# A change to a kernel

A Trainium2 kernel in Tile. Each change is traced through the code before it is run; then its result is given, and at the end why.

## The inputs

From the reference program:

~~~python
D_MODEL = 1024
BATCH = 1
SEQ = 256
DEPTH = 2
N_MIXERS = 2
N_RET = (DEPTH + 1) // 2
N_LRU = DEPTH // 2
RET_HEADS = D_MODEL // 256
RET_DK = 256
RET_DV = 2 * RET_DK
RET_QK_W = RET_HEADS * RET_DK
RET_V_W = RET_HEADS * RET_DV
RET_CHUNK = 128
ROPE_BASE = 10000.0
LRU_WIDTH = 1536
LRU_BLOCK = 256
LRU_BLOCKS = LRU_WIDTH // LRU_BLOCK
LRU_CONV = 4
LRU_C = 8.0
D_FF = ((8 * D_MODEL // 3 + 255) // 256) * 256
NORM_EPS = 1e-6
DEPTH_2 = 1
GRID_W = 64
CTX_LEN = 256
D_MIX = D_MODEL
HEAD_DIM = 64
RW_W = D_MIX // 4
RW_H = RW_W // HEAD_DIM
RW_DH = HEAD_DIM
RW_LW = 64
RW_LA = 64
RW_LG = 128
NA_W = D_MIX // 2
NA_H = NA_W // HEAD_DIM
NA_KR = 8
NA_KC = 16
SC_W = D_MIX - RW_W - NA_W
SC_K = 3
PEER_H = 8
PEER_NKEYS = 128
PEER_N = PEER_NKEYS * PEER_NKEYS
PEER_DQ = 256
PEER_TOPK = 16
PEER_CHUNK = 128
GN_EPS = 64e-5
NEG_INF = -1e30
IN_SPLITS = (RW_W, RW_W, RW_W, 2 * RW_LW, 2 * RW_LA, RW_LG, NA_W, NA_W, NA_W, SC_W, SC_W, SC_W)
D_IN = sum(IN_SPLITS)
def setup_inputs(seed=0):
    out = dict(first_inputs(seed))
    for name, value in second_inputs(seed + 1).items():
        if name != "x":
            out[name + "_2"] = value
    return out
def setup_inputs(seed=0):
    import zlib
    import numpy as np
    out = dict(_drawn_inputs(seed))
    spreads = {}
    factors = {'lru_gate_b': 8.0,
     'ctx_2': 4.643,
     'ada_b_2': 5.884,
     'norm1_g_2': 8.0,
     'norm2_g_2': 22.01,
     'rw_w_up_2': 64.0,
     'rw_a0_2': 200.0,
     'rw_a_up_2': 37.682,
     'rw_k_k_2': 200.0,
     'rw_k_a_2': 200.0,
     'rw_lnx_g_2': 200.0,
     'na_rpb_2': 200.0,
     'peer_q_w_2': 2.994,
     'peer_sub_keys_2': 3.002,
     'peer_u_2': 3.339,
     'peer_v_2': 2.968,
     'final_g_2': 22.529,
     'c_ctx_2': 2.94,
     'rw_w0_2': 8.0}
    for name, (base, spread) in spreads.items():
        noise = np.random.default_rng([zlib.crc32(name.encode()), seed]).standard_normal(out[name].shape)
        drawn = base * np.exp(spread * noise) if base else spread * noise
        out[name] = jnp.asarray(drawn.astype(out[name].dtype))
    for name, factor in factors.items():
        out[name] = (out[name] * factor).astype(out[name].dtype)
    return out
~~~

## The kernel

This version passes the check below. Parts that the changes do not touch are left out, as marked.

~~~python
import numpy as np
from contextlib import ExitStack
import concourse.bass as bass
import concourse.tile as tile
from concourse import mybir
F32 = mybir.dt.float32
F32R = mybir.dt.float32r
BF = mybir.dt.bfloat16
I32 = mybir.dt.int32
U32 = mybir.dt.uint32
AF = mybir.ActivationFunctionType
OP = mybir.AluOpType
AX = mybir.AxisListType
PSUM = bass.MemoryType.PSUM
# ... lines 15 to 29 left out
def layout(inp):
# ... lines 31 to 33 left out
    o["ctx"] = g["ctx_2"][0]
# ... lines 35 to 57 left out
    for n, s in zip("r k v w a g q K V b c x".split(), (256, 256, 256, 128, 128, 128, 512, 512, 512, 256, 256, 256)):
# ... lines 59 to 81 left out
    for name, a in [("conv_w", cols(g["lru_conv_w"][0])), ("conv_b", cols(g["lru_conv_b"][0])),
# ... lines 83 to 88 left out
        p.append(a)
# ... lines 90 to 120 left out
class Weights:
# ... lines 122 to 133 left out
    def make(self, i):
# ... lines 135 to 138 left out
        pool = k.wpools[i % len(k.wpools)]
        hi = pool.tile([128, 1024], F32R, name="whi")
        lo = pool.tile([128, 1024], F32R, name="wlo")
        nc.scalar.activation(hi, st, AF.Copy)
        nc.vector.tensor_tensor(lo, st, hi.bitcast(F32), OP.subtract)
        self.tiles[i] = (hi, lo)
class Kernel:
    def __init__(self, tc, I, out, dbg=None):
        self.tc, self.nc, self.I, self.out, self.dbg = tc, tc.nc, I, out, dbg or {}
# ... lines 148 to 153 stand in the diff
    def rsqrt(self, src, scale, eps, n=1):
        nc, sm = self.nc, self.sm
        v = sm.tile([128, n], F32, name="nv")
        h = sm.tile([128, n], F32, name="nh")
        y = sm.tile([128, n], F32, name="ny")
        a = sm.tile([128, n], F32, name="na")
        i = sm.tile([128, n], I32, name="ni")
        nc.vector.tensor_scalar(v, src, scale, eps, OP.mult, OP.add)
        nc.vector.tensor_scalar(h, v, -0.5, None, OP.mult)
        nc.vector.tensor_scalar(i, v.bitcast(I32), 1, None, OP.logical_shift_right)
        nc.vector.tensor_scalar(y.bitcast(I32), i, -1.0, float(0x5f3759df), OP.mult, OP.add)
        for _ in range(3):
            if n == 1:
                nc.vector.scalar_tensor_tensor(a, y, y, h, OP.mult, OP.mult)
            else:
                nc.vector.tensor_tensor(a, y, y, OP.mult)
                nc.vector.tensor_tensor(a, a, h, OP.mult)
            nc.vector.scalar_tensor_tensor(y, a, 1.5, y, OP.add, OP.mult)
        return y
    def rstd(self, parts):
# ... lines 174 to 188 stand in the diff
    def split(self, src, hi, lo):
        self.nc.scalar.activation(hi, src, AF.Copy)
        self.nc.vector.tensor_tensor(lo, src, hi.bitcast(F32), OP.subtract)
    def mm3(self, out, xh, xl, wh, wl, first, last):
        mm = self.nc.tensor.matmul
        mm(out, xh, wh, start=first, stop=False)
        mm(out, xh, wl, start=False, stop=False)
        mm(out, xl, wh, start=False, stop=last)
    def grow(self, i):
# ... lines 198 to 200 left out
    def norm_T(self, t, g):
        nc = self.nc
        r = self.rstd(self.halves(self.x[t]))
        for h in range(2):
            s = slice(h * 512, h * 512 + 512)
            xn = self.wk.tile([128, 512], F32, name="T0")
# ... lines 207 to 209 left out
            self.split(p, self.xh[:, h * 4:h * 4 + 4, ts], self.xl[:, h * 4:h * 4 + 4, ts])
    def in_chunk(self, t, ps, q, ci, nb=512):
# ... lines 212 to 218 left out
    def out_chunk(self, t, i, n, ci, ah, al, done):
        wh, wl = self.W.get(ci)
        if i == 0:
            self.po[t] = [self.acc.tile([128, 512], F32, name="acc") for _ in range(2)]
        for h in range(2):
            s = slice(h * 512, h * 512 + 512)
            self.mm3(self.po[t][h], ah, al, wh[:, s], wl[:, s], i == 0, i == n - 1)
        if i == n - 1:
            done(t, self.po[t])
    def residual(self, g):
        def done(t, po):
            nc = self.nc
            r = self.rstd(po)
            for h in range(2):
                s = slice(h * 512, h * 512 + 512)
                m = self.wk.tile([128, 512], F32, name="T1")
                nc.vector.scalar_tensor_tensor(m, po[h], r, g[:, s], OP.mult, OP.mult)
# ... lines 236 to 250 left out
    def retention(self):
        nc, I, wk = self.nc, self.I, self.wk
        ci, co = self.W.add(I["w_ret_in"]), self.W.add(I["w_ret_out"])
        st = {}
        def in_step(t, i):
# ... lines 256 to 262 left out
            if q == 0:
                st[t] = self.acc.tile([128, 512], F32, name="acc")
# ... lines 265 to 267 left out
        def qk(t, h, ps):
            p = ps.rearrange("p (a b) -> p a b", b=128)
            a = wk.tile([128, 4, 128], F32, name="T1")
            b = wk.tile([128, 4, 128], F32, name="T2")
# ... lines 272 to 276 left out
            pt = self.transpose4(o.rearrange("p a b -> p (a b)"), 4)
            st["qk", t, h] = self.act.tile([128, 4, 128], F32, name="Q")
            nc.scalar.activation(st["qk", t, h], pt, AF.Copy)
        def val(t, h, ps):
            st["v", t, h] = self.act.tile([128, 512], F32, name="Q")
            nc.scalar.activation(st["v", t, h], ps, AF.Copy)
        def gate(t, h, ps):
            sg = wk.tile([128, 512], F32, name="T1")
            nc.scalar.activation(sg, ps, AF.Silu)
            sc = self.pt.tile([128, 4, 128], F32, name="pt")
# ... lines 287 to 290 left out
            pT = wk.tile([128, 2, 128], F32, name="T2")
            nc.vector.tensor_tensor(pT[:, :t + 1], sc[:, :t + 1], self.dec[:, h, 1 - t:2], OP.mult)
            po = self.acc.tile([128, 512], F32, name="acc")
            for j in range(t + 1):
                nc.tensor.matmul(po, pT[:, j, :], st["v", j, h], start=j == 0, stop=j == t)
            bs = self.sm.tile([128, 6], F32, name="bs")
            mv = self.sm.tile([128, 2], F32, name="mv")
            nc.vector.bn_stats(bs, po)
# ... lines 299 to 301 left out
            nc.vector.tensor_scalar(o, po, mv[:, 0:1], r, OP.subtract, OP.mult)
# ... lines 303 to 305 left out
            self.split(p, oh[:, 4 * h:4 * h + 4, :], ol[:, 4 * h:4 * h + 4, :])
# ... lines 307 to 311 left out
    def ffn(self, l):
        nc, I, wk = self.nc, self.I, self.wk
        ci, co = self.W.add(I[f"w_ffn_in{l}"]), self.W.add(I[f"w_ffn_out{l}"])
        st = {}
        def in_step(t, i):
# ... lines 317 to 322 left out
            if q == 0:
                st[t] = self.acc.tile([128, 512], F32, name="acc")
            self.in_chunk(t, st[t], q, ci[i])
            if q == 3:
                p = st.pop(t)
                s = wk.tile([128, 256], F32, name="T1")
                h = wk.tile([128, 256], F32, name="T2")
                nc.scalar.activation(s, p[:, :256], AF.Silu)
                nc.vector.tensor_tensor(h, s, p[:, 256:], OP.mult)
                pt = self.transpose4(h, 2)
                hh, hl = st["h", t]
                self.split(pt, hh[:, 2 * b:2 * b + 2, :], hl[:, 2 * b:2 * b + 2, :])
# ... lines 335 to 339 left out
    def lru_params(self):
# ... lines 341 to 343 left out
        m, e, s, s2, acc, rc = t("m"), t("e"), t("s"), t("s2"), t("acc"), t("rc")
# ... lines 345 to 351 left out
        nc.vector.memset(acc, 1.0 / 19)
        for n in (17, 15, 13, 11, 9, 7, 5, 3, 1):
            nc.vector.tensor_tensor(acc, acc, s2, OP.mult)
            nc.vector.tensor_scalar(acc, acc, 1.0 / n, None, OP.add)
        nc.vector.tensor_tensor(acc, acc, s, OP.mult)
        nc.vector.tensor_scalar(m, m, 0.0, None, OP.max)
        nc.vector.scalar_tensor_tensor(acc, acc, 2.0, m, OP.mult, OP.add)
        nc.vector.tensor_scalar(acc, acc, -8.0, None, OP.mult)
        self.sp8 = acc
    def rglru(self):
        nc, I, wk = self.nc, self.I, self.wk
# ... lines 363 to 366 left out
        def in_step(t, i):
# ... lines 368 to 375 left out
            if q == 0:
                st[t] = self.acc.tile([128, 512], F32, name="acc")
# ... lines 378 to 380 left out
        def y_block(t, b, ps):
            y = wk.tile([128, 512], F32, name="T1")
# ... lines 383 to 385 left out
            nc.scalar.activation(yt, p, AF.Copy)
        def u_block(t, b, ps):
            u0 = wk.tile([128, 512], F32, name="T1")
            nc.scalar.activation(u0, ps, AF.Copy)
            p = self.transpose4(u0, 4)
            cs = slice(4 * b, 4 * b + 4)
            u = wk.tile([128, 4, 131], F32, name="T2")
            nc.vector.tensor_copy(u[:, :, 0:3], tail[:, cs])
            nc.scalar.activation(u[:, :, 3:131], p, AF.Copy)
            if t == 0:
                nc.vector.tensor_copy(tail[:, cs], u[:, :, 128:131])
# ... lines 397 to 404 left out
            for n2 in range(2):
                n = 2 * b + n2
                gw = []
                for g in range(2):
                    w = self.gwp.tile([128, 512], F32, name="gw")
                    nc.sync.dma_start(w, I["gate_w"][n, g])
                    gw.append(w.rearrange("p (k j) -> p k j", k=2))
                pg = self.acc.tile([128, 512], F32, name="acc").rearrange("p (a t) -> p a t", a=4)
# ... lines 413 to 423 left out
            nc.vector.tensor_tensor(r, r, self.sp8[:, cs, None].to_broadcast([128, 4, 128]), OP.mult)
            nc.scalar.activation(a, r, AF.Exp)
            nc.scalar.activation(s, r, AF.Tanh)
# ... lines 427 to 432 left out
            h = wk.tile([128, 4, 128], F32, name="T1")
# ... lines 434 to 436 left out
            if t == 0:
                nc.vector.tensor_copy(hlast[:, cs], h[:, :, 127])
            nc.vector.tensor_tensor(h, h, st.pop(("y", t, b)), OP.mult)
            hh, hl = st["h", t]
            self.split(h, hh[:, cs], hl[:, cs])
# ... lines 442 to 446 left out
    def first_block(self, es):
        nc, I, tc = self.nc, self.I, self.tc
        P = lambda **k: es.enter_context(tc.tile_pool(**k))
        self.gp = P(name="gp", bufs=2)
        self.wk = P(name="wk", bufs=2)
        self.act = P(name="act", bufs=1)
        cp = P(name="c1", bufs=1)
        self.gwp = P(name="gwp", bufs=2)
# ... lines 455 to 465 left out
        stop = self.dbg.get("stop", 9)
# ... lines 467 to 476 left out
    def norm_mod(self, t, src, s, b):
        nc = self.nc
        r = self.rstd(self.halves(src))
        ts = slice(t * 128, t * 128 + 128)
        for h in range(2):
            xn = self.wk.tile([128, 512], F32, name="T0")
            nc.vector.tensor_scalar(xn, src[:, h * 512:h * 512 + 512], r, None, OP.mult)
            p = self.transpose4(xn, 4)
            y = self.wk.tile([128, 4, 128], F32, name="T1")
# ... lines 486 to 488 left out
            self.split(y, self.xh[:, h * 4:h * 4 + 4, ts], self.xl[:, h * 4:h * 4 + 4, ts])
    def modulation(self, pool):
# ... lines 491 to 497 left out
        for b in range(48):
            w = pool.tile([128, D], F32, name="adaw", bufs=3)
            nc.sync.dma_start(w, I["ada"][b])
            for i, m in enumerate((self.mod, self.modc)):
                if i == 0 or b < 16:
                    j = pool.tile([128, D], BF, name="adaj", bufs=2)
# ... lines 504 to 509 left out
        for i, (m, n, o) in enumerate(((self.mod, "n1", 8), (self.modc, "n1", 8), (self.mod, "n2", 32))):
            s = self.con.tile([128, 8], F32, name=f"sc{i}")
            nc.vector.scalar_tensor_tensor(s, m[:, o:o + 8], 1.0, self.par(n, 0, 8), OP.add, OP.mult)
            self.sc.append(s)
    def mod_row(self, o, dst):
        nc = self.nc
        for h in range(2):
            ps = self.acc.tile([128, 512], F32, name="acc")
            for j in range(4):
                k = o + 4 * h + j
# ... lines 520 to 530 stand in the diff
            evac(n, ps)
    def rwkv(self, kt, vt, rt, lw, la, s0):
        nc, rw, I = self.nc, self.rw, self.I
        lat = rt is not None
        H64 = [slice(0, 64), slice(64, 128)]
        nt = 3 if lat else 2
        cht = rw.tile([128, 3, 2, 256], F32, name="cht")
        vv = rw.tile([128, 2, 2, 256], F32, name="vv")
        for t in range(2):
# ... lines 540 to 543 left out
            nc.vector.tensor_tensor(kk, kt[t], self.rows[:, 0:256], OP.mult)
# ... lines 545 to 549 left out
            for i, src in enumerate([kk, kt[t], rt[t] if lat else None][:nt]):
                p = self.transpose4(src, 2)
                nc.scalar.activation(cht[:, i, :, ts], p, AF.Copy)
            pv = self.acc.tile([128, 512], F32, name="acc")[:, :256]
            nc.tensor.matmul(pv, self.flip, vt[1 - t], start=True, stop=True)
            nc.scalar.activation(vv[:, t, 1], pv, AF.Copy)
            nc.scalar.activation(vv[:, t, 0], vt[t], AF.Copy)
# ... lines 557 to 561 left out
        for d in range(2):
            for i, src in enumerate((lw, la)):
                ps = self.acc.tile([128, 512], F32, name="acc").rearrange("p (a b) -> p a b", a=2)
                for hp in range(2):
                    nc.tensor.matmul(ps[:, hp, :], self.wup[H64[d], i * 256 + hp * 128:i * 256 + hp * 128 + 128],
                                     src[H64[d], :], start=True, stop=True)
# ... lines 568 to 584 left out
        rho = rw.tile([128, 2, 2, 256], F32, name="rho") if lat else None
        c8 = lambda x: x.rearrange("p h (c t) -> p h c t", c=8)
        for d in range(2):
# ... lines 588 to 599 left out
            if lat:
# ... lines 601 to 607 left out
        for t in range(2):
            for e in range(2):
                pa = self.acc.tile([128, 512], F32, name="acc")[:, :128].rearrange("p (j s) -> p j s", j=4)
                for j in range(4):
                    for c in range(4):
                        cs = slice(t * 128 + 32 * c, t * 128 + 32 * c + 32)
                        nc.tensor.matmul(pa[32 * c:32 * c + 32, j, :], al[H64[e], j // 2, j % 2, cs],
                                         be[H64[e], j // 2, j % 2, cs], start=True, stop=True)
                nc.scalar.activation(abc[:, t, 4 * e:4 * e + 4], pa, AF.Copy)
# ... lines 617 to 634 left out
        TT = rw.tile([128, 2, 8, 128], F32, name="TT")
# ... lines 636 to 640 left out
        for t in range(2):
            for src, dst in ((al, at), (be, bt), (ka, ktm)):
                pt = self.pt.tile([128, 4, 128], F32, name="pt")
                for j in range(4):
                    nc.tensor.transpose(pt[:, j], src[:, j // 2, j % 2, t * 128:t * 128 + 128], self.ident)
                nc.scalar.activation(dst[:, t], pt, AF.Copy)
        U = rw.tile([128, 2, 8, 64], F32, name="U")
        aM = rw.tile([128, 2, 4, 128], F32, name="cht")
        def masked(lhs, rhs, t, e, strict):
            ts = slice(t * 128, t * 128 + 128)
            pk = self.acc.tile([128, 512], F32, name="acc").rearrange("p (j t) -> p j t", j=4)
            for j in range(4):
                nc.tensor.matmul(pk[:, j], lhs[H64[e], j // 2, j % 2, ts], rhs[H64[e], j // 2, j % 2, ts], start=True, stop=True)
# ... lines 654 to 657 left out
        for t in range(2):
            pa = self.acc.tile([128, 512], F32, name="acc").rearrange("p (j t) -> p j t", j=4)
            for e in range(2):
                m = masked(ka, al, t, e, 1)
                p1 = self.acc.tile([128, 512], F32, name="acc")[:, :256].rearrange("p (j i) -> p j i", j=4)
# ... lines 663 to 665 left out
                nc.scalar.activation(m1, p1, AF.Copy)
                p2 = self.acc.tile([128, 512], F32, name="acc")[:, :256].rearrange("p (j i) -> p j i", j=4)
                for j in range(4):
                    nc.tensor.matmul(p2[:, j], TT[:, t, 4 * e + j], m1[:, j], start=True, stop=True)
                nc.scalar.activation(U[:, t, 4 * e:4 * e + 4], p2, AF.Copy)
                for j in range(4):
                    nc.tensor.matmul(pa[H64[e], j], at[:, t, j, e * 64:e * 64 + 64], TT[:, t, 4 * e + j], start=True, stop=True)
            nc.scalar.activation(aM[:, t], pa, AF.Copy)
        S = rw.tile([128, 9, 4, 64], F32, name="xs")
        if lat:
            nc.vector.tensor_copy(S[:, 0], s0)
        else:
            nc.vector.memset(S[:, 0], 0.0)
# ... lines 679 to 690 stand in the diff
            pS = self.acc.tile([128, 512], F32, name="acc")[:, :256].rearrange("p (j i) -> p j i", j=4)
            for e in range(2):
                for j in range(4):
                    nc.tensor.matmul(pS[H64[e], j], ktm[cs, t, j, e * 64:e * 64 + 64], vv[cs, t, j // 2, hcol(j, e)],
                                     start=j == 0, stop=False, skip_group_check=True)
            for e in range(2):
                for j in range(4):
                    nc.tensor.matmul(pS[H64[e], j], bt[cs, t, j, e * 64:e * 64 + 64], U[cs, t, 4 * e + j], start=False, stop=True,
                                     skip_group_check=True)
            nc.vector.tensor_tensor(S[:, k + 1], pS, wk, OP.mult)
            nc.vector.tensor_tensor(S[:, k + 1], S[:, k + 1], sw, OP.add)
        if not lat:
            nc.vector.tensor_copy(s0, S[:, 8])
            self.dump(s0, "s0")
            return
        yr = rw.tile([128, 2, 4, 64], F32, name="cht")
        y0 = rw.tile([128, 2, 4, 64], F32, name="TT")
        he = lambda x, e: x.rearrange("p (h e) i -> p h e i", e=2)[:, :, e]
        for t in range(2):
            for e in range(2):
                rk = masked(ka, rho, t, e, 0)
                rb = masked(be, rho, t, e, 0)
                py = self.acc.tile([128, 512], F32, name="acc")[:, :256].rearrange("p (j i) -> p j i", j=4)
                for j in range(4):
                    nc.tensor.matmul(py[:, j], rk[:, j], vv[:, t, j // 2, hcol(j, e)], start=j == 0, stop=False,
                                     skip_group_check=True)
                    nc.tensor.matmul(py[:, j], rb[:, j], U[:, t, 4 * e + j], start=False, stop=False, skip_group_check=True)
                    for c in range(4):
                        k = 4 * t + c
                        nc.tensor.matmul(py[32 * c:32 * c + 32, j], rho[H64[e], j // 2, j % 2, k * 32:k * 32 + 32],
                                         S[H64[e], k, j], start=False, stop=True, skip_group_check=True)
                nc.scalar.activation(he(y0[:, t], e), py[:, 0:2], AF.Copy)
                nc.scalar.activation(he(yr[:, t], e), py[:, 2:4], AF.Copy)
        for t in range(2):
            pf = self.acc.tile([128, 512], F32, name="acc")[:, :256]
# ... lines 726 to 732 stand in the diff
        bs = sm.tile([128, 4, 6], F32, name="bs4")
        mv = sm.tile([128, 4, 2], F32, name="mv4")
        for h in range(4):
            nc.vector.bn_stats(bs[:, h], y[:, h])
            nc.vector.bn_aggr(mv[:, h], bs[:, h])
        rs = self.rsqrt(mv[:, :, 1], 1.0, 64e-5, 4)
        b4 = lambda x: x[:, :, None].to_broadcast([128, 4, 64])
        v4 = lambda x: x.rearrange("p (h c) -> p h c", h=4)
        nc.vector.tensor_tensor(y, y, mv[:, :, 0:1].to_broadcast([128, 4, 64]), OP.subtract)
        nc.vector.tensor_tensor(y, y, b4(rs), OP.mult)
        nc.vector.tensor_tensor(y, y, v4(self.rows[:, 512:768]), OP.mult)
        q = rw.tile([128, 256], F32, name="r0", bufs=2)
        nc.vector.tensor_tensor(q, r, k, OP.mult)
        nc.vector.tensor_tensor(q, q, self.rows[:, 256:512], OP.mult)
        bo = sm.tile([128, 4], F32, name="bo")
        nc.vector.tensor_reduce(bo, v4(q), AX.X, OP.add)
        nc.vector.tensor_tensor(v4(q), v4(v), b4(bo), OP.mult)
        yf = y.rearrange("p h c -> p (h c)")
        nc.vector.tensor_tensor(yf, yf, q, OP.add)
        pg = self.acc.tile([128, 512], F32, name="acc")[:, :256]
        nc.tensor.matmul(pg, self.sgT[:, ts], self.wup[:, 512:768], start=True, stop=True)
        nc.vector.tensor_tensor(yf, yf, pg, OP.mult)
        p = self.transpose4(yf, 2)
        self.split(p, self.xh[:, 0:2, ts], self.xl[:, 0:2, ts])
    def attention(self, pool):
        nc, I = self.nc, self.I
# ... lines 759 to 788 stand in the diff
        z = self.bcx
        cx = self.rw.tile([128, 2, 258], F32, name="sy")
        nc.vector.memset(cx[:, :, 0:1], 0.0)
        nc.vector.memset(cx[:, :, 257:258], 0.0)
        nc.vector.tensor_tensor(cx[:, :, 1:257], z[:, 2:4], z[:, 4:6], OP.mult)
        o = self.rw.tile([128, 2, 256], F32, name="sx")
        for j in range(2):
            nc.vector.tensor_scalar(o[:, j], cx[:, j, 0:256], self.par("sc_w", j), None, OP.mult)
            for i in (1, 2):
                nc.vector.scalar_tensor_tensor(o[:, j], cx[:, j, i:i + 256], self.par("sc_w", 2 * i + j), o[:, j], OP.mult, OP.add)
        nc.vector.tensor_tensor(o, o, z[:, 0:2], OP.mult)
        self.split(o, self.xh[:, 6:8, :], self.xl[:, 6:8, :])
    def mixing(self):
        nc, I, tc = self.nc, self.I, self.tc
        with ExitStack() as es:
            P = lambda **k: es.enter_context(tc.tile_pool(**k))
            self.dram = P(name="dram", bufs=1, space=DRAM)
            self.rw = P(name="rw", bufs=1)
# ... lines 807 to 814 stand in the diff
            nc.scalar.dma_start(self.wup, I["w_up"])
            self.mask = mp.tile([128, 2, 128], F32, name="mask")
            nc.scalar.dma_start(self.mask.rearrange("p a b -> p (a b)"), I["k_mask"])
            self.kscan = mp.tile([128, 8, 33], F32, name="kscan")
# ... lines 819 to 831 stand in the diff
                nc.sync.dma_start(xc, I["ctx"][t * 128:t * 128 + 128])
                self.norm_mod(t, xc, self.sc[1], self.modc[:, 0:8])
            def c_step(t, i):
                b, q = divmod(i, 4)
                if q == 0:
                    st[t] = self.acc.tile([128, 512], F32, name="acc")
                self.in_chunk(t, st[t], q, c1[i])
                if q == 3:
                    nc.scalar.activation((ckv, self.Vc)[b][t], st.pop(t), AF.Copy)
# ... lines 841 to 850 stand in the diff
            v = [mp.tile([128, 256], F32, name=f"v{t}") for t in range(2)]
            self.qT = mp.tile([128, 4, 256], F32, name="qT")
            self.KT = mp.tile([128, 4, 256], F32, name="KT")
            self.bcx = self.rw.tile([128, 6, 256], F32, name="cht")
            self.sgT = mp.tile([128, 256], F32, name="sgT")
            lw, la = [mp.tile([128, 256], F32, name=n) for n in ("lw", "la")]
            def l_step(t, i):
                if i == 0:
                    self.norm_mod(t, self.x[t], self.sc[0], self.mod[:, 0:8])
                b, q = divmod(i, 4)
                if q == 0:
                    st[t] = self.acc.tile([128, 512], F32, name="acc")
# ... lines 863 to 866 left out
                if i in (3, 7):
                    nc.scalar.activation((rk, self.V)[b][t], st.pop(t), AF.Copy)
                elif i == 9:
                    nc.scalar.activation(v[t], st.pop(t)[:, :256], AF.Copy)
            self.step(10, l_step)
            self.flush(2)
            def l_evac(n, ps):
                if n == 0:
                    nc.scalar.activation(lw, ps, AF.Tanh)
                elif n == 1:
                    nc.scalar.activation(la, ps, AF.Copy)
                elif n < 6:
                    nc.scalar.activation(self.qT[:, n - 2], ps, AF.Copy, scale=0.125)
                elif n < 10:
                    nc.scalar.activation(self.KT[:, n - 6], ps, AF.Copy)
                elif n == 10:
# ... lines 883 to 892 stand in the diff
        if name in self.dbg.get("dump", {}):
            self.nc.sync.dma_start(self.dbg["dump"][name], ap)
    def peer(self):
        nc, I, tc = self.nc, self.I, self.tc
        with ExitStack() as es:
            P = lambda **k: es.enter_context(tc.tile_pool(**k))
            self.acc = P(name="acc3", bufs=5, space=PSUM)
            self.pt = P(name="pt3", bufs=3, space=PSUM)
            gp = P(name="gp3", bufs=1)
            tk = P(name="tk", bufs=1)
            io = gp.tile([128, 128], F32, name="iota")
            nc.gpsimd.iota(io, pattern=[[1, 128]], base=0, channel_multiplier=0, allow_small_or_imprecise_dtypes=True)
            i1T, i2T, gT = [gp.tile([128, 256], F32, name=n) for n in ("i1T", "i2T", "gT")]
            wo, wq = self.W.add(I["w_out2"]), self.W.add(I["w_pq"])
            st = {}
            with ExitStack() as e1:
                we = e1.enter_context(tc.tile_pool(name="we3", bufs=4, side="right"))
# ... lines 910 to 915 stand in the diff
                for j in range(4):
                    nc.scalar.dma_start(sk[:, j], I["subk"][j])
                def done(t, po):
                    for h in range(2):
                        s = slice(h * 512, h * 512 + 512)
                        m = self.wk.tile([128, 512], F32, name="T1")
                        nc.vector.tensor_tensor(m, po[h], g1[:, s], OP.mult)
                        nc.vector.tensor_tensor(self.x[t][:, s], self.x[t][:, s], m, OP.add)
# ... lines 924 to 926 left out
                def q_step(t, i):
# ... lines 928 to 932 left out
                    if q == 0:
                        st[t] = self.acc.tile([128, 512], F32, name="acc")
                    self.in_chunk(t, st[t], q, wq[i])
                    if q == 3:
                        qs = self.wk.tile([128, 512], F32, name="T2")
                        nc.scalar.activation(qs, st.pop(t), AF.Copy)
                        p = self.transpose4(qs, 4)
                        qT = self.wk.tile([128, 4, 128], F32, name="T3")
                        nc.scalar.activation(qT, p, AF.Copy)
                        ps = self.pt.tile([128, 4, 128], F32, name="pt")
                        for j in range(4):
                            nc.tensor.matmul(ps[:, j], qT[:, j], sk[:, b, j * 128:j * 128 + 128], start=True, stop=True)
                        s = self.wk.tile([128, 4, 128], F32, name="T0")
                        nc.scalar.activation(s, ps, AF.Copy)
                        for j in range(4):
                            self.top16(st["v", t][:, 4 * b + j], st["i", t][:, 4 * b + j], s[:, j])
                self.step(8, o_step)
                self.step(16, q_step)
                self.flush(4)
                for t in range(2):
# ... lines 953 to 958 stand in the diff
            with ExitStack() as e2:
# ... lines 960 to 965 stand in the diff
                        ps = self.acc.tile([128, 512], F32, name="acc").rearrange("p (a t) -> p a t", a=2)
                    for k in range(8):
                        s = slice(k * 128, k * 128 + 128)
# ... lines 969 to 974 stand in the diff
                        t = 4 * t4 + j
                        o2 = oh.tile([128, 128], F32, name="o2")
                        o1 = oh.tile([128, 128], F32, name="o1")
                        nc.gpsimd.tensor_scalar(o2, io, i2T[:, t:t + 1], None, OP.is_equal)
                        nc.vector.tensor_scalar(o1, io, i1T[:, t:t + 1], gT[:, t:t + 1], OP.is_equal, OP.mult)
# ... lines 980 to 985 stand in the diff
                        b = slice(c % 8, c % 8 + 2)
                        hh, hl = self.xh[:, b], self.xl[:, b]
                        self.split(gA[:, c:c + 2], hh, hl)
                    vh, vl = self.W.get(cv[c])
                    for t in range(2):
                        ts = slice(t * 128, t * 128 + 128)
# ... lines 992 to 997 stand in the diff
            self.mod_row(40, g2)
            fg = fp.tile([128, D], F32, name="fg")
            nc.scalar.dma_start(fg, bcast(I["final_g"]))
            for t in range(2):
                for h in range(2):
                    s = slice(h * 512, h * 512 + 512)
                    m = self.wk.tile([128, 512], F32, name="T1")
                    nc.vector.tensor_tensor(m, po[t][h], g2[:, s], OP.mult)
# ... lines 1006 to 1017 left out
    def route(self, t, tk, v, ix, io, i1T, i2T, gT):
# ... lines 1019 to 1030 left out
        for i, (op, arg) in enumerate(((OP.logical_shift_right, 4), (OP.bitwise_and, 15))):
# ... lines 1032 to 1042 left out
            res.append(r)
# ... lines 1044 to 1050 left out
        for src, dst in zip(res + [e], (i1T, i2T, gT)):
            p = self.transpose4(src.rearrange("p a b -> p (a b)"), 1)
            nc.scalar.activation(dst[:, ts], p[:, 0], AF.Copy)
    def run(self):
        nc, I, tc = self.nc, self.I, self.tc
        with ExitStack() as es:
            P = lambda **k: es.enter_context(tc.tile_pool(**k))
            self.con = P(name="con", bufs=1)
            self.sm = P(name="sm", bufs=3)
            self.wst = P(name="wst", bufs=3)
            self.wp = P(name="wp", bufs=3)
# ... lines 1062 to 1072 left out
            start, stop = self.dbg.get("start", 0), self.dbg.get("stop", 9)
            if start == 0:
                with ExitStack() as e1:
                    p = lambda **k: e1.enter_context(tc.tile_pool(**k))
                    self.acc = p(name="acc", bufs=5, space=PSUM)
                    self.pt = p(name="pt", bufs=3, space=PSUM)
                    self.we = p(name="we", bufs=4, side="right")
                    self.wpools = [self.we, self.wp, self.we, self.wp, self.we, self.wp, self.we]
                    with ExitStack() as e2:
                        self.first_block(e2)
# ... lines 1083 to 1088 stand in the diff
            else:
                for t in range(2):
                    nc.sync.dma_start(self.out[t * 128:t * 128 + 128], self.x[t])
def body(tc, I, out, dbg=None):
    Kernel(tc, I, out, dbg).run()
def kernel(**inputs):
    import concourse.bacc as _bacc
    from concourse.bass_utils import run_bass_kernel_spmd as _run
    arrays = layout(inputs)
# ... lines 1098 to 1104 left out
~~~

## The check

Each version is built for the chip and then run in the instruction-level simulator with its race detector on. The run must end, and the outputs must be finite and agree with the reference within bounds. A version can fail by a data race, a semaphore race, a deadlock, NaN or inf, wrong values, a read of memory that it has not written, or a refusal by the build. The simulator fills memory that was never written with NaN and refuses most reads of bytes that still belong to an earlier tile. Tile gives a tile its slot at its first write; tiles of one tag take their slots in the order in which the code first writes them, while other ready work may be reordered; a deadlock over slots is found when the kernel is built.

## Change 1, to the kernel above

~~~diff
--- before.py
+++ after.py
@@ -148,6 +148,9 @@
         self.W = Weights(self, 2)
         self.po = {}
         self.steps = [[], []]
+    def mark(self, name):
+        if "marks" in self.dbg:
+            self.dbg["marks"].append((name, int(self.nc.get_next_instruction_name().split("-")[1])))
     def par(self, name, i=0, n=1):
         o, _ = PARAMS[name]
         return self.params[:, o + i:o + i + n]
@@ -174,15 +177,15 @@
         nc = self.nc
         ss = self.sm.tile([128, 2], F32, name="ss")
         for i, p in enumerate(parts):
-            j = self.wk.tile([128, 512], BF, name="junk")
+            j = self.wk.tile([128, 512], BF, name="junk", bufs=1)
             nc.scalar.activation(j, p, AF.Square, accum_out=ss[:, i:i + 1])
         s1 = self.sm.tile([128, 1], F32, name="s1")
         nc.vector.tensor_tensor(s1, ss[:, 0:1], ss[:, 1:2], OP.add)
         return self.rsqrt(s1, 1.0 / D, EPS)
     def halves(self, x):
         return [x[:, 0:512], x[:, 512:1024]]
-    def transpose4(self, src, n):
-        pt = self.pt.tile([128, 4, 128], F32, name="pt")
+    def transpose4(self, src, n, pool=None):
+        pt = (pool or self.pt).tile([128, 4, 128], F32, name="pt")
         for j in range(n):
             self.nc.tensor.transpose(pt[:, j, :], src[:, j * 128:(j + 1) * 128], self.ident)
         return pt[:, :n, :]
@@ -520,11 +523,11 @@
                 nc.tensor.matmul(ps[:, j * 128:j * 128 + 128], self.mod[:, k:k + 1].to_broadcast([128, 128]), self.ident,
                                  start=True, stop=True)
             nc.scalar.activation(dst[:, h * 512:h * 512 + 512], ps, AF.Copy)
-    def stationary_blocks(self, chunks, evac):
+    def stationary_blocks(self, chunks, evac, pool=None):
         nc = self.nc
         for n, ci in enumerate(chunks):
             wh, wl = self.W.get(ci)
-            ps = self.acc.tile([128, 512], F32, name="acc")[:, :256]
+            ps = (pool or self.acc).tile([128, 512], F32, name="acc")[:, :256]
             for k in range(8):
                 s = slice(k * 128, k * 128 + 128)
                 self.mm3(ps, wh[:, s], wl[:, s], self.xh[:, k], self.xl[:, k], k == 0, k == 7)
@@ -679,12 +682,12 @@
         for k in range(8):
             t, c = divmod(k, 4)
             cs = slice(32 * c, 32 * c + 32)
-            pu = self.pu.tile([128, 2, 512], F32, name="pu")
             for e in range(2):
+                pu = self.acc.tile([128, 512], F32, name="acc")
                 for j in range(4):
-                    nc.tensor.matmul(pu[cs, e, j * 64:j * 64 + 64], aM[H64[e], t, j, cs], S[H64[e], k, j], start=True, stop=True)
-            u4 = U[cs, t].rearrange("p (e j) i -> p e (j i)", e=2)
-            nc.vector.tensor_tensor(u4, u4, pu[cs, :, :256], OP.add)
+                    nc.tensor.matmul(pu[cs, j * 64:j * 64 + 64], aM[H64[e], t, j, cs], S[H64[e], k, j], start=True, stop=True)
+                u4 = U[cs, t, 4 * e:4 * e + 4].rearrange("p j i -> p (j i)")
+                nc.vector.tensor_tensor(u4, u4, pu[cs, :256], OP.add)
             wk = wc[:, :, k:k + 1].to_broadcast([128, 4, 64])
             sw = rw.tile([128, 4, 64], F32, name="sw")
             nc.vector.tensor_tensor(sw, S[:, k], wk, OP.mult)
@@ -726,7 +729,7 @@
             nc.tensor.matmul(pf, self.flip, yr[:, 1 - t].rearrange("p h i -> p (h i)"), start=True, stop=True)
             yf = y0[:, t].rearrange("p h i -> p (h i)")
             nc.vector.tensor_tensor(yf, yf, pf, OP.add)
-            self.rwkv_out(t, y0[:, t], kt[t], vt[t], rt[t])
+        return y0
     def rwkv_out(self, t, y, k, v, r):
         nc, rw, sm = self.nc, self.rw, self.sm
         ts = slice(t * 128, t * 128 + 128)
@@ -759,30 +762,30 @@
         for t in range(2):
             ts = slice(t * 128, t * 128 + 128)
             rs = self.sm.tile([128, 8], F32, name="ars")
-            po = self.acc.tile([128, 512], F32, name="acc").rearrange("p (h i) -> p h i", h=8)
+            po = self.fpo.tile([128, 512], F32, name="acc").rearrange("p (h i) -> p h i", h=8)
             for h in range(8):
                 es_, hp = slice((h % 2) * 64, (h % 2) * 64 + 64), h // 2
                 b = pool.tile([128, 256], F32, name="bias", bufs=2)
                 nc.sync.dma_start(b, I["bias"][t, :, h * 256:h * 256 + 256])
-                ps = self.acc.tile([128, 512], F32, name="acc")
+                ps = self.facc.tile([128, 512], F32, name="acc")
                 for i, kT in enumerate((self.KT, self.KcT)):
                     nc.tensor.matmul(ps[:, i * 256:i * 256 + 256], self.qT[es_, hp, ts], kT[es_, hp, :], start=True, stop=True)
                 nc.vector.tensor_tensor(ps[:, 0:256], ps[:, 0:256], b, OP.add)
                 mx = self.sm.tile([128, 1], F32, name="mx")
                 nc.vector.tensor_reduce(mx, ps, AX.X, OP.max)
                 nc.vector.tensor_scalar(mx, mx, -1.0, None, OP.mult)
-                p = self.wk.tile([128, 512], F32, name="T0")
+                p = self.wk.tile([128, 512], F32, name="FT0")
                 sm = self.sm.tile([128, 1], F32, name="asum")
                 nc.scalar.activation(p, ps, AF.Exp, bias=mx, accum_out=sm)
                 nc.vector.reciprocal(rs[:, h:h + 1], sm)
-                pt = self.transpose4(p, 4)
-                pT = self.wk.tile([128, 4, 128], F32, name="T1")
+                pt = self.transpose4(p, 4, self.fpt)
+                pT = self.wk.tile([128, 4, 128], F32, name="FT1")
                 nc.scalar.activation(pT, pt, AF.Copy)
                 for j, v in enumerate(self.V + self.Vc):
                     nc.tensor.matmul(po[:, h], pT[:, j], v[:, h * 64:h * 64 + 64], start=j == 0, stop=j == 3)
-            y = self.wk.tile([128, 8, 64], F32, name="T2")
+            y = self.wk.tile([128, 8, 64], F32, name="FT2")
             nc.vector.tensor_tensor(y, po, rs[:, :, None].to_broadcast([128, 8, 64]), OP.mult)
-            p = self.transpose4(y.rearrange("p h i -> p (h i)"), 4)
+            p = self.transpose4(y.rearrange("p h i -> p (h i)"), 4, self.fpt)
             self.split(p, self.xh[:, 2:6, ts], self.xl[:, 2:6, ts])
     def short_conv(self, pool):
         nc = self.nc
@@ -807,8 +810,10 @@
             self.wk = P(name="wk2", bufs=2)
             mp = P(name="mp", bufs=1)
             self.acc = P(name="acc2", bufs=4, space=PSUM)
-            self.pt = P(name="pt2", bufs=2, space=PSUM)
-            self.pu = P(name="pu", bufs=1, space=PSUM)
+            self.pt = P(name="pt2", bufs=1, space=PSUM)
+            self.facc = P(name="facc", bufs=1, space=PSUM)
+            self.fpo = P(name="fpo", bufs=1, space=PSUM)
+            self.fpt = P(name="fpt", bufs=1, space=PSUM)
             self.rows = mp.tile([128, 768], F32, name="rows")
             nc.scalar.dma_start(self.rows, bcast(I["rows"]))
             self.wup = mp.tile([128, 768], F32, name="wup")
@@ -819,13 +824,14 @@
             nc.scalar.dma_start(self.kscan.rearrange("p a b -> p (a b)"), I["k_scan"])
             self.flip = mp.tile([128, 128], F32, name="flip")
             nc.scalar.dma_start(self.flip, I["k_flip"])
-            ckv = [mp.tile([128, 512], F32, name=f"rk{t}") for t in range(2)]
+            ckv = [mp.tile([128, 512], F32, name=f"ckv{t}") for t in range(2)]
             self.Vc = [mp.tile([128, 512], F32, name=f"Vc{t}") for t in range(2)]
             self.KcT = mp.tile([128, 4, 256], F32, name="KcT")
-            lw, la = [mp.tile([128, 256], F32, name=n) for n in ("lwc", "lac")]
+            lwc, lac = [mp.tile([128, 256], F32, name=n) for n in ("lwc", "lac")]
             s0 = mp.tile([128, 4, 64], F32, name="s0")
             c1, c2 = self.W.add(I["w_c1"]), self.W.add(I["w_c2"])
             st = {}
+            self.mark("ctx in")
             xcs = self.rw.tile([128, 2, D], F32, name="TT")
             for t in range(2):
                 xc = xcs[:, t]
@@ -841,10 +847,10 @@
             self.step(8, c_step)
             self.flush(1)
             def c_evac(n, ps):
-                dst, f = ((lw, AF.Tanh), (la, AF.Copy))[n] if n < 2 else (self.KcT[:, n - 2], AF.Copy)
+                dst, f = ((lwc, AF.Tanh), (lac, AF.Copy))[n] if n < 2 else (self.KcT[:, n - 2], AF.Copy)
                 nc.scalar.activation(dst, ps, f)
             self.stationary_blocks(c2, c_evac)
-            self.rwkv([x[:, 0:256] for x in ckv], [x[:, 256:512] for x in ckv], None, lw, la, s0)
+            self.mark("lat in")
             l1, l2 = self.W.add(I["w_l1"]), self.W.add(I["w_l2"])
             rk = [mp.tile([128, 512], F32, name=f"rk{t}") for t in range(2)]
             self.V = [mp.tile([128, 512], F32, name=f"V{t}") for t in range(2)]
@@ -883,10 +889,20 @@
                     nc.scalar.activation(self.sgT, ps, AF.Sigmoid)
                 else:
                     nc.scalar.activation(self.bcx[:, n - 11], ps, AF.Copy)
-            self.stationary_blocks(l2, l_evac)
+            self.stationary_blocks(l2[:2], l_evac)
+            self.mark("ctx rwkv")
+            self.rwkv([x[:, 0:256] for x in ckv], [x[:, 256:512] for x in ckv], None, lwc, lac, s0)
+            self.mark("lat rwkv")
+            y0 = self.rwkv([x[:, 256:512] for x in rk], v, [x[:, 0:256] for x in rk], lw, la, s0)
+            self.mark("lat in2")
+            self.stationary_blocks(l2[2:], lambda n, ps: l_evac(n + 2, ps), self.facc)
+            self.mark("conv")
             self.short_conv(mp)
+            self.mark("attn")
             self.attention(mp)
-            self.rwkv([x[:, 256:512] for x in rk], v, [x[:, 0:256] for x in rk], lw, la, s0)
+            self.mark("rwkv out")
+            for t in range(2):
+                self.rwkv_out(t, y0[:, t], rk[t][:, 256:512], v[t], rk[t][:, 0:256])
             self.dump(self.xh.bitcast(F32), "yh")
             self.dump(self.xl.bitcast(F32), "yl")
     def dump(self, ap, name):
@@ -910,6 +926,7 @@
                 self.wpools = [we, self.wp, we, self.wp, we, self.wp, we]
                 self.wk = e1.enter_context(tc.tile_pool(name="wk3", bufs=2))
                 qp = e1.enter_context(tc.tile_pool(name="qp", bufs=1))
+                self.mark("out2+pq")
                 g1 = qp.tile([128, D], F32, name="g1")
                 self.mod_row(16, g1)
                 sk = qp.tile([128, 4, 512], F32, name="sk")
@@ -953,6 +970,7 @@
                     self.dump(self.x[t], f"xl{t}")
                     self.dump(st["v", t], f"tv{t}")
                 self.dump(self.xh.bitcast(F32), "hl2")
+            self.mark("route")
             self.wpools = [self.wp]
             for t in range(2):
                 self.route(t, tk, st["v", t], st["i", t], io, i1T, i2T, gT)
@@ -960,6 +978,7 @@
                 gA = e2.enter_context(tc.tile_pool(name="gA", bufs=1, side="right")).tile([128, 128, 256], F32, name="gA")
                 oh = e2.enter_context(tc.tile_pool(name="oh", bufs=2))
                 cu, cv = self.W.add(I["peer_u"]), self.W.add(I["peer_v"])
+                self.mark("u")
                 for c in range(128):
                     wh, wl = self.W.get(cu[c])
                     if c % 2 == 0:
@@ -969,6 +988,7 @@
                         self.mm3(ps[:, c % 2], wh[:, s], wl[:, s], self.xh[:, k], self.xl[:, k], k == 0, k == 7)
                     if c % 2:
                         nc.scalar.activation(gA[:, c - 1:c + 1], ps, AF.Gelu_apprx_tanh)
+                self.mark("G")
                 for t4 in range(64):
                     pg = self.acc.tile([128, 512], F32, name="acc").rearrange("p (j c) -> p j c", j=4)
                     for j in range(4):
@@ -980,6 +1000,7 @@
                         nc.tensor.matmul(pg[:, j], o2, o1, start=True, stop=True)
                     gv = gA[:, :, 4 * t4:4 * t4 + 4].rearrange("p c j -> p j c")
                     nc.vector.tensor_tensor(gv, gv, pg, OP.mult)
+                self.mark("v")
                 po = [[self.acc.tile([128, 512], F32, name="acc") for _ in range(2)] for _ in range(2)]
                 for c in range(128):
                     if c % 2 == 0:
@@ -992,6 +1013,7 @@
                         for h in range(2):
                             s = slice(h * 512, h * 512 + 512)
                             self.mm3(po[t][h], hh[:, c % 2, ts], hl[:, c % 2, ts], vh[:, s], vl[:, s], c == 0, c == 127)
+            self.mark("final")
             self.wk = P(name="wk4", bufs=2)
             fp = P(name="fp", bufs=1)
             g2 = fp.tile([128, D], F32, name="g2")
@@ -1083,6 +1105,7 @@
             if stop >= 5:
                 self.wpools = [self.wp]
                 with tc.tile_pool(name="modp", bufs=1) as mp:
+                    self.mark("mods")
                     self.modulation(mp)
                 self.mixing()
                 self.peer()
~~~

### Trace

1. The hunks, in order.
 - `mark`: new method, appends only when `"marks" in self.dbg`.
 - `rstd`: tag `junk` goes to `bufs=1`.
 - `transpose4` and `stationary_blocks`: optional `pool`.
 - Recurrence: `pu` [128, 2, 512] (two banks, pool `pu`) becomes one `acc` tile per `e`, with a vector add per `e`.
 - `rwkv`: no longer calls `rwkv_out`, returns `y0`.
 - `attention`: `fpo`, `facc`, `fpt` PSUM pools; tags FT0, FT1, FT2.
 - `mixing`: `pt2` 2 to 1, pool `pu` removed, three pools of one bank each; `ckv` gets its own tags; `lwc`, `lac` renamed.
 - Order in `mixing`: `l2[:2]`, ctx rwkv, lat rwkv, `l2[2:]`, conv, attention, `rwkv_out`.
 - `peer` and `run`: marks only.

2. Marks. The constructor stores `dbg or {}` and `kernel` runs without marks as far as printed, so `get_next_instruction_name` is reached only under a debug key. No instruction is added.

3. PSUM count. Before: acc2 4 + pt2 2 + pu 1×2 banks = 8. After: acc2 4 + pt2 1 + facc 1 + fpo 1 + fpt 1 = 8. Each tile is 512 fp32 = 2 KiB, one bank. The count fits exactly.

4. Recurrence, k=0: t=0, c=0, cs=0:32. For e=0, `pu` is a new acc tile; four matmuls with K=64 on partitions 0:64 write `pu[0:32, j*64:j*64+64]`, columns 0..255. `u4 = U[cs, t, 0:4]` rearranged to [32, 256]; U is [128, 2, 8, 64], so 4×64 is contiguous. `pu[cs, :256]` is [32, 256]. For e=1, `U[cs, t, 4:8]`, the same indices 4e+j as the former `(e j)` view. k=4: t=1, c=0. k=7: t=1, c=3, cs=96:128. All shapes agree, and the vector add has only one PSUM input.

5. Do two row tiles now meet in one bank? The Trainium skill's page on PSUM says TensorE writes from different row tiles of one tiling mode into one bank × quadrant at the same time collide. Formerly the second dim of `pu` gave each a bank. Now `pu = self.acc.tile(...)` stands inside `for e`, so each e again has its own tile and live tiles do not share a bank. When the slot comes round again, the vector add that read it must have finished, and that add waits for its matmuls. Closed by the placement of the tile call.

6. acc slots inside that loop: pu(e0), pu(e1), pS are live, at most 3 of 4, each with a reader that does not need a later acc tile. In the block before it: pa is held while pk, p1, p2 pass, each evacuated by scalar or `masked`. Four slots were already the budget there. No cycle.

7. `pt2` at one buffer. Printed users in mixing: `transpose4` in `norm_mod`, in rwkv (`nc.scalar.activation(cht[:, i, :, ts], p, AF.Copy)`), the loop `dst[:, t], pt`, and `rwkv_out` with `split`. Each is read before the next is written; none holds two. Lines 617 to 634 and 636 to 640 are left out, so a second live `pt` there cannot be excluded, nor inferred.

8. Attention with single banks. h=0: ps in facc, matmuls, bias add, max, Exp read it; then h=1 takes the slot after Exp. The h=1 matmuls use rows 64:128, a different row tile into the same bank, but the release waits for Exp, which followed h=0's matmuls. `po` in fpo holds through h=0..7 and is read by the `y` multiply; t=1's po is written afterwards, and nothing before that multiply needs it. fpt: `pt` read by Copy into FT1, then free; the final transpose is read by `split`. There is no cyclic wait.

9. facc is also used by `l2[2:]`: each `ps` is read in `l_evac` before the next. Its tag comes first in code, attention later. Closes.

10. Indices: `l2[:2]` calls l_evac with n=0, 1 writing `lw`, `la`. `l2[2:]` with `n + 2` gives 2..5 to qT, 6..9 to KT, 10 to sgT, 11..16 to `bcx[:, 0..5]`. `W.get` still visits chunks in ascending order, so the lookahead sees the same sequence. `W.add`'s return type is in lines left out, but it is indexed everywhere as a sequence.

11. Does anything overwrite xh/xl before `l2[2:]` reads all eight k? Earlier, lat rwkv ended in `self.split(p, self.xh[:, 0:2, ts], ...)`. That split sits in `rwkv_out`, now called after `l2[2:]`. Conv writes 6:8 and attention 2:6, also after. The printed rwkv lines do not write xh. The three ranges together still cover 0..7.

12. Tag `cht`, one slot: `bcx` is obtained by a tile() call before both rwkv calls, which take `cht`, `aM` and `yr` under that tag. A slot is given at first write; bcx is first written at n=11, after `yr` was last read by the flip matmul. Its last read is in short_conv. No stale read and no cycle.

13. Tag `TT`: xcs (8 KiB, read by norm_mod), ctx TT, lat TT, then `y0`, held until `rwkv_out`. Conv uses `sy`, `sx`; attention uses wk and mp tags; `rwkv_out` uses `r0`. Nothing asks for TT while y0 lives.

14. Names before reads. ctx rwkv reads ckv (written in c_step), lwc, lac (c_evac). Separate `ckv` tags: rk is written in the code before ctx rwkv reads ckv; sharing rk0/rk1 would have made rk's writes wait for those reads, and the rename prevents it. s0 is written by ctx rwkv, then copied by lat `S[:, 0]`. `rwkv_out` reads rk, v, sgT, rows, wup, all in mp with own tags.

15. `junk` with one buffer: two ScalarE Squares write it, nobody reads; Tile orders writer after writer.

16. SBUF growth in mixing: ckv 2×2 KiB = +4; FT0 and FT1, two buffers of 2 KiB each = +8; FT2 replaces T2 if no hidden user; junk −1. Net about +11 KiB. Visible mp is near 47 KiB, wk2 near 21, wst 12, wp 24, xh, xl and x near 24; rw has many tags in lines left out, so the total cannot be formed against about 208 KiB. A refusal for space remains possible but is not shown.

17. Weighing: no printed line breaks data flow or ordering. The riskiest new access is bcx's late write into the `cht` slot, closed by slot assignment at first write; the recurrence's row tiles are closed by a tile per e. What remains is SBUF space, then a hidden double use of `pt`. The forecast is that the version passes.

Verdict before the run: it passes the check (chance of passing: 80 in 100).

### Result

The version passed the check.

## Why change 1 passed

A near version read memory that it had not written, or went out of bounds:

~~~text
RuntimeError: Attempt to read data for sbuf tensor sgT_7135 (id: 1422) accessed memory that's potentially conflicting with
  - wlo_6254 (line 141, 
~~~

From that version to this one (the hunks that bear on the fault; 9 others are left out):

~~~diff
--- before.py
+++ after.py
@@ -730,5 +730,5 @@
             yf = y0[:, t].rearrange("p h i -> p (h i)")
             nc.vector.tensor_tensor(yf, yf, pf, OP.add)
-            self.rwkv_out(t, y0[:, t], kt[t], vt[t], rt[t])
+        return y0
     def rwkv_out(self, t, y, k, v, r):
         nc, rw, sm = self.nc, self.rw, self.sm
@@ -890,13 +892,16 @@
             self.stationary_blocks(l2[:2], l_evac)
             self.mark("ctx rwkv")
-            self.rwkv([x[:, 0:256] for x in ckv], [x[:, 256:512] for x in ckv], None, lw, la, s0)
+            self.rwkv([x[:, 0:256] for x in ckv], [x[:, 256:512] for x in ckv], None, lwc, lac, s0)
             self.mark("lat rwkv")
-            self.rwkv([x[:, 256:512] for x in rk], v, [x[:, 0:256] for x in rk], lw, la, s0)
+            y0 = self.rwkv([x[:, 256:512] for x in rk], v, [x[:, 0:256] for x in rk], lw, la, s0)
             self.mark("lat in2")
-            self.stationary_blocks(l2[2:], lambda n, ps: l_evac(n + 2, ps))
+            self.stationary_blocks(l2[2:], lambda n, ps: l_evac(n + 2, ps), self.facc)
             self.mark("conv")
             self.short_conv(mp)
             self.mark("attn")
             self.attention(mp)
+            self.mark("rwkv out")
+            for t in range(2):
+                self.rwkv_out(t, y0[:, t], rk[t][:, 256:512], v[t], rk[t][:, 0:256])
             self.dump(self.xh.bitcast(F32), "yh")
             self.dump(self.xl.bitcast(F32), "yl")
~~~

The easiest place to break is the late second half of the latent projection. `self.sgT` is written only by `l_evac` at `n == 10`, so inside `self.stationary_blocks(l2[2:], ...)`, and `rwkv_out` reads it in `nc.tensor.matmul(pg, self.sgT[:, ts], ...)`.

In the near version `rwkv` still ended with `self.rwkv_out(t, y0[:, t], kt[t], vt[t], rt[t])`, and the latent `rwkv` ran before `l2[2:]`. The message shows that read: `sgT_7135` had no data of its own, and its bytes still counted as those of `wlo_6254`, likely a weight tile of a pool already closed.

Here `return y0` replaces the call, and the loop over `rwkv_out` stands after `l2[2:]`. The deciding rule, a tile must be written before it is read, comes from the check and the message.

The same move protects `xh` and `xl`: the early call would have split into `self.xh[:, 0:2, ts]` before `l2[2:]` multiplied all eight `k` (not run, as the read stopped it first). The names `lwc`, `lac` close another fault: the near version passed the rebound latent `lw, la` to the context `rwkv`. `y0` survives because it keeps its slot until its last read in `rwkv_out`; no printed line between takes the tag `TT`, so nothing waits for that slot.

On a chip. No chip run of this version is shown, and a pass in the simulator leaves that open.

The trace in hindsight. The forecast was right. Steps 10 and 11 decided it: they place the write of `sgT` at `n == 10` in `l2[2:]` and `rwkv_out` after it. Step 14 lists `sgT` among the reads without joining it to that write, and never names the read before write as the main danger. Step 12 is false in "both rwkv calls, which take `cht`, `aM` and `yr`": the context call returns at `if not lat`, before `yr`. The eight banks, the 11 KiB growth and the chunk indices recount correctly. Steps 7 and 16 left doubts on left-out lines; the pass settles that the build finds space and that one `pt2` buffer causes no deadlock.

To carry over. When a projection is cut in two and its second part moved behind a consumer, list each tile the second part writes and each source it still reads, then check that no helper called inside the consumer reads the former or overwrites the latter.
